# A change to a kernel

A Trainium2 kernel in raw Bass. Each change is traced through the code before it is run; then its result is given, and at the end why.

## The inputs

From the reference program:

~~~python
D_MODEL = 1024
BATCH = 1
SEQ = 512
DEPTH = 2
GRID_W = 64
CTX_LEN = 256
MLA_HEADS = 8
QK_NOPE = 64
QK_ROPE = 32
V_HEAD = 64
Q_LORA = 384
KV_LORA = 256
AXIS_ROPE = QK_ROPE // 2
ROPE_BASE = 10000.0
Q_BLOCK = 128
FNET_GROUPS = 4
FNET_GROUP_W = 64
FNET_W = FNET_GROUPS * FNET_GROUP_W
HYENA_W = 256
HYENA_CONV = 3
FILTER_EMB = 33
FILTER_ORDER = 64
DECAY_TARGET = 1e-2
FAST_DECAY_PCT = 0.3
SLOW_DECAY_PCT = 1.5
MLA_W = MLA_HEADS * V_HEAD
MIX_W = MLA_W + FNET_W + HYENA_W
OFF_Q = 0
OFF_KV = OFF_Q + Q_LORA
OFF_KR = OFF_KV + KV_LORA
OFF_F = OFF_KR + QK_ROPE
OFF_H = OFF_F + FNET_W
IN_W = OFF_H + 3 * HYENA_W
D_FF = 4 * D_MODEL
N_MOD = 6
EPS = 1e-6
N_MIXERS = 2
N_A_LAYERS = (DEPTH + 1) // 2
N_B_LAYERS = DEPTH // 2
HG_EXPAND = 128
HG_HEADS = D_MODEL // HG_EXPAND
HG_KDIM = HG_EXPAND
HG_VDIM = D_MODEL // HG_HEADS
HG_CHUNK = 32
ATT_HEAD_DIM = 128
ATT_HEADS = D_MODEL // ATT_HEAD_DIM
DILATED_GROUPS = ((128, 1), (512, 4), (2048, 16))
ROPE_THETA = 500000.0
def setup_inputs(seed=0):
    out = dict(first_inputs(seed))
    for name, value in second_inputs(seed + 1).items():
        if name != "x":
            out[name + "_2"] = value
    return out
def setup_inputs(seed=0):
    import zlib
    import numpy as np
    out = dict(_drawn_inputs(seed))
    spreads = {}
    factors = {'ctx': 3.389,
     'norm1_g': 2.864,
     'q_norm_g': 8.0,
     'kv_norm_g': 7.142,
     'hy_conv_b': 8.0,
     'hy_b1': 8.0,
     'hy_freq': 8.0,
     'hy_b2': 8.0}
    for name, (base, spread) in spreads.items():
        noise = np.random.default_rng([zlib.crc32(name.encode()), seed]).standard_normal(out[name].shape)
        drawn = base * np.exp(spread * noise) if base else spread * noise
        out[name] = jnp.asarray(drawn.astype(out[name].dtype))
    for name, factor in factors.items():
        out[name] = (out[name] * factor).astype(out[name].dtype)
    return out
~~~

## The kernel

This version passes the check below. Parts that the changes do not touch are left out, as marked.

~~~python
import itertools
import math
from contextlib import ExitStack, contextmanager
import numpy as np
import concourse.bass as bass
from concourse import mybir
F32 = mybir.dt.float32
F32R = mybir.dt.float32r
I32 = mybir.dt.int32
ALU = mybir.AluOpType
ACT = mybir.ActivationFunctionType
AX = mybir.AxisListType.X
P = 128
D = 1024
KD = D // P
LX, LC = 512, 256
T = LX + LC
X_COLS, C_COLS = (0, LX), (LX, T)
DEPTH = 2
EPS = 1e-6
HEADS, NOPE, ROPE, VDIM = 8, 64, 32, 64
QK = NOPE + ROPE
# ... lines 23 to 48 left out
    def __init__(self, nc, name, step=1):
        self.sem = nc.alloc_semaphore(name)
        self.step, self.start, self.sent = step, 0, 0
        self.turn = None
# ... lines 53 to 56 left out
    def at(self, n):
        value = (self.start + n) * self.step
        return value if self.turn is None else value + self.turn[0] * (self.turn[1] * self.step)
# ... lines 60 to 65 left out
class Signals:
# ... lines 67 to 92 left out
        self.landed = signal("landed", "tables_landed", 16)
# ... lines 94 to 116 left out
    def landing(self, name):
        return self.called(name, 16)
# ... lines 119 to 131 left out
    def stage(self, nc, own=False):
        before = list(self.named)
# ... lines 134 to 141 left out
    def loop(self, nc, n, **per_turn):
        before = {s: s.start for s in self.all()}
# ... lines 144 to 157 left out
    def __init__(self, ctx, nc, name, shape):
        self.hi = ctx.enter_context(nc.sbuf_tensor(name + "_hi", shape, F32R))
        self.lo = ctx.enter_context(nc.sbuf_tensor(name + "_lo", shape, F32R))
        self.parts = (self.hi, self.lo)
class SplitAt:
    def __init__(self, nc, name, shape, at):
        size = 4 * shape[1] * shape[2]
        self.hi = nc.alloc_sbuf_tensor_at(name + "_hi", shape, F32R, offset=at)
        self.lo = nc.alloc_sbuf_tensor_at(name + "_lo", shape, F32R, offset=at + size)
        self.parts = (self.hi, self.lo)
class Side:
    def __init__(self, w, s, c0, n, bias):
        self.w, self.s, self.c0, self.n, self.bias = w, s, c0, n, bias
class Unit:
    def __init__(self, src, kt, n, jobs):
        self.src, self.kt, self.n, self.jobs = src, kt, n, jobs
    def place(self, slot):
        return slot[:, 0:self.kt * self.n].rearrange("p (k n) -> p k n", k=self.kt)
    def pieces(self, slot):
        if not isinstance(self.src, tuple):
            return [(self.place(slot), self.src)]
        to = self.place(slot).rearrange("p k (s n) -> p s k n", s=2)
        return [(to[:, s], src) for s, src in enumerate(self.src)]
class Job:
    def __init__(self, w, a, acts, kt, m, n, engine, evac, kind="keep", hidden=None, dst=None, needs=(),
                 after=(), weights_first=True, square=None, where=None, make=None, taken=None, unit=None,
                 ready=None):
        self.where = where
        self.unit, self.ready = unit, ready or {}
        self.make, self.taken = make, taken
        self.w, self.a, self.acts, self.kt, self.m, self.n = w, a, acts, kt, m, n
        self.engine, self.evac, self.kind, self.hidden, self.dst = engine, evac, kind, hidden, dst
        self.needs, self.after, self.weights_first = needs, after, weights_first
        self.square, self.wide, self.sums, self.by_pool, self.slow = square, None, None, False, False
def cut(w, r0, r1, c0, n=UNIT, jobs=()):
    src = w[r0:r1, bass.ds(c0, n)].rearrange("(k p) n -> p k n", p=P)
# ... lines 194 to 197 left out
    for at in itertools.chain((BEFORE,), main):
# ... lines 199 to 213 left out
    def gpsimd(self, pool):
        yield from ()
class Region:
    def __init__(self, S, M, slots, banks):
        self.S, self.M, self.slots, self.banks = S, M, slots, banks
        self.jobs, self.units, self.sides, self.taken = [], [], [], {}
        self.landed, self.loaded = [0] * RING, M.loaded
        M.loaded = 0
        self.held, self.slot_turn = {}, -1
        self.group_of = {}
        self.count = {"act": 0, "dve": 0}
        self.halved, self.n_wide, self.n_sums, self.last_sums = {}, 0, 0, None
        self.n_split = self.n_square = self.turn = self.norms = self.norm_batches = self.posts = self.blocks_split = 0
# ... lines 227 to 263 left out
        self.banks, self.turn = banks, 0
# ... lines 265 to 274 left out
    def wait_done(self, eng, j):
        done = self.S.by_act if j.engine == "act" else self.S.by_dve
        eng.wait_ge(done.sem, done.at(j.nth))
    def sync(self, sp):
        S, M = self.S, self.M
# ... lines 280 to 287 left out
    def products(self, pe, j, k0, k1, base, share, cols=None, ready=None):
        S, M = self.S, self.M
# ... lines 290 to 339 left out
        S = self.S
# ... lines 341 to 352 left out
        S = self.S
# ... lines 354 to 368 left out
        S, M = self.S, self.M
# ... lines 370 to 381 left out
        S, M, unit = self.S, self.M, self.units[u]
        landed = S.weights[u % RING]
# ... lines 384 to 388 left out
        S, M = self.S, self.M
# ... lines 390 to 438 left out
        S, M, unit = self.S, self.M, self.units[u]
# ... lines 440 to 443 left out
        S, M = self.S, self.M
# ... lines 445 to 482 left out
        self.M.loaded = len(ahead)
# ... lines 484 to 503 left out
class NormThread(Thread):
    SUM_BANK = 7
    def __init__(self, R, src, a, b, width, scale, bias, split, start, squares, limit, gains=0, lag=1):
        self.S, self.M, self.src, self.a, self.b, self.width = R.S, R.M, src, a, b, width
        self.scale, self.bias, self.split, self.start, self.squares = scale, bias, split, start, squares
        self.limit, self.gains, self.lag = limit, gains, lag
        self.kk = 1024 // (b - a)
        self.n_batches = KD // self.kk
        self.first, self.batch0 = R.norms, R.norm_batches
        R.norms += 1
        R.norm_batches += self.n_batches if split else 0
        R.sides.append(self)
    def needs(self):
        return {i * self.kk: [(self.S["norm_lo"], self.batch0 + i + 1)] for i in range(self.n_batches)}
    def at(self, step):
        return self.start + min(self.lag + step, self.limit)
# ... lines 520 to 526 left out
        S, M, n = self.S, self.M, self.first
# ... lines 528 to 535 left out
        M, a, b = self.M, self.a, self.b
# ... lines 537 to 542 left out
        S = self.S
# ... lines 544 to 547 left out
    def high_parts(self, act, step, pace=0.5):
        S, a, b = self.S, self.a, self.b
        for i in range(self.n_batches):
# ... lines 551 to 561 left out
            act.activation(self.split.hi[:, ks, a:b], scr, ACT.Copy).then_inc(*S["norm_hi"].one)
    def product(self, dve, i):
        S, a, b = self.S, self.a, self.b
# ... lines 565 to 569 left out
        S = self.S
# ... lines 571 to 574 left out
        S, a, b = self.S, self.a, self.b
# ... lines 576 to 595 left out
    def __init__(self, R, sides, residual_at, *args):
        self.sides, self.wides, self.residual_at = sides, R.n_wide, residual_at
        super().__init__(R, *args)
# ... lines 599 to 601 left out
        S, M, n, a, b = self.S, self.M, self.first, self.a, self.b
# ... lines 603 to 616 left out
        S, M, a, b = self.S, self.M, self.a, self.b
# ... lines 618 to 634 left out
        S, M, a, b = self.S, self.M, self.a, self.b
# ... lines 636 to 652 left out
    def __init__(self, R, y, last, *args):
        self.y, self.last, self.sums = y, last, R.n_sums
        self.post = R.posts
        R.posts += 1
        super().__init__(R, *args)
# ... lines 658 to 660 left out
        S, M, n, a, b = self.S, self.M, self.post, self.a, self.b
# ... lines 662 to 675 left out
        S, M, n = self.S, self.M, self.post
# ... lines 677 to 689 left out
        S, M, n, a, b = self.S, self.M, self.post, self.a, self.b
# ... lines 691 to 702 left out
        S, M, n, a, b = self.S, self.M, self.post, self.a, self.b
# ... lines 704 to 711 left out
        S = self.S
# ... lines 713 to 715 left out
        S, n = self.S, self.post
# ... lines 717 to 735 left out
class LeaveThread(Thread):
    def __init__(self, R, B, dst, border, half, start):
        self.R, self.S, self.M, self.tok, self.dst, self.border, self.start = R, R.S, R.M, B.tokens, dst, border, start
        self.half = half
        self.items = [(2 * half + t, kh) for t in range(2) for kh in range(2)]
        self.banks = (0, 1, 2, 3) if half else (6,) * 4
        self.former = [R.taken[b] for b in self.banks] if half else []
        self.n0 = 4 * half
        R.sides.append(self)
    def engine(self, i):
        return "act" if i % 2 else "dve"
    def kept(self, eng, n):
# ... lines 748 to 751 left out
        S, M = self.S, self.M
        for i, ((t, kh), bank) in enumerate(zip(self.items, self.banks)):
# ... lines 754 to 764 left out
        S, M = self.S, self.M
# ... lines 766 to 768 left out
    def scalar(self, act):
        for i in (1, 3):
            yield self.start + i // 2
            to, src = self.keep(act, i)
            act.activation(to, src, ACT.Copy).then_inc(*self.S["left_by_act"].one)
    def vector(self, dve):
        for i in (0, 2):
            yield self.start + i // 2
            to, src = self.keep(dve, i)
            dve.tensor_copy(to, src).then_inc(*self.S["left_by_dve"].one)
    def sync(self, sp):
        S = self.S
# ... lines 781 to 787 left out
class SplitThread(Thread):
    def __init__(self, R, blocks, split, lo, hi, start, made=()):
        self.made = made
        self.S, self.blocks, self.split, self.lo, self.hi, self.start = R.S, blocks, split, lo, hi, start
        self.first = R.blocks_split
        R.blocks_split += len(blocks)
        R.sides.append(self)
    def needs(self):
        return {k: [(self.S["block_lo"], self.first + n + 1)] for n, (k, _) in enumerate(self.blocks)}
    def scalar(self, act):
# ... lines 798 to 800 left out
        for k, block in self.blocks:
            act.activation(self.split.hi[:, k, self.lo:self.hi], block, ACT.Copy).then_inc(*self.S["block_hi"].one)
    def vector(self, dve):
        S = self.S
# ... lines 805 to 809 left out
class SideThread(Thread):
    TURN_BANKS = (6, 5)
    WIDE = 512
    def __init__(self, R, plan, sw, sa, start, pitch, gains, lag=2, free=()):
        self.S, self.M, self.plan, self.sw, self.sa = R.S, R.M, plan, sw, sa
        self.gains, self.lag, self.free = gains, lag, free
        self.times, self.done = [start], [0]
        for side, _ in plan:
            self.times.append(self.times[-1] + pitch[side.n - 1])
            self.done.append(self.done[-1] + (KD - 1) * side.n)
        self.quiet = []
        R.sides += [self, SideStore(self)]
    def at(self, u, k):
        at = self.times[u] + (self.times[u + 1] - self.times[u]) * k / KD
        for a, b in self.quiet:
            at += b - a if at > a else 0
        return at
# ... lines 827 to 830 left out
    def sync(self, sp):
        S, n = self.S, 4 * len(self.plan)
        for i in range(n):
# ... lines 834 to 841 left out
            elif i >= 2:
                sp.wait_ge(S.side_step.sem, S.side_step.at(self.done[former] + (2 * r + 2) * self.plan[former][0].n))
# ... lines 844 to 847 left out
        S, M = self.S, self.M
# ... lines 849 to 860 left out
    def vector(self, dve):
        S, M = self.S, self.M
        for u, (side, _) in enumerate(self.plan):
            for k in range(KD):
# ... lines 865 to 871 left out
                for c in range(side.n):
# ... lines 873 to 877 left out
                    else:
                        dve.wait_ge(S.side_step.sem, S.side_step.at(self.done[u] + (k - 1) * side.n + c + 1))
# ... lines 880 to 884 left out
    def __init__(self, side):
        self.side = side
    def vector(self, dve):
        S, M, sides = self.side.S, self.side.M, self.side
# ... lines 889 to 915 left out
def norm(nc, S, M, src, kt, width, groups, out, scale, bias=None, split=None, k0=0, add=None, summed=None):
# ... lines 917 to 919 left out
    with S.stage(nc) as block:
        @block.scalar
        def _(act):
# ... lines 923 to 934 left out
            for k in range(kt if add is None else 0):
# ... lines 936 to 943 left out
                if split:
                    act.wait_ge(S.scaled.sem, S.scaled.at(k + 1))
                    act.activation(split.hi[:, k0 + k, lo:hi], M.f[:, k % 2, 0:w], ACT.Copy).then_inc(*S.hi.one)
# ... lines 947 to 999 left out
def px_cut(io, l, c0, jobs=()):
# ... lines 1001 to 1034 left out
def run_braided(nc, S, threads):
    with S.stage(nc, own=True) as block:
# ... lines 1037 to 1043 left out
        def _(act):
            braid([t.scalar(act) for t in threads])
        @block.vector
        def _(dve):
            braid([t.vector(dve) for t in threads])
        @block.gpsimd
        def _(pool):
            braid([t.gpsimd(pool) for t in threads])
class BankOwners:
    def __init__(self, M):
        self.M, self.owner = M, {}
    def claim(self, pe, bank, *freed):
        for sig, n in self.owner.pop(bank, ()):
            pe.wait_ge(sig.sem, sig.at(n))
        self.owner[bank] = freed
class MixerBuffers:
    def __init__(self, nc, S, M, io, l, base):
        self.nc, self.S, self.M, self.io, self.l = nc, S, M, io, l
        self.banks = BankOwners(M)
        self.last = l == DEPTH - 1
        self.per_head = 2 if self.last else 3
        def sb(name, shape, kb):
            return nc.alloc_sbuf_tensor_at(f"{name}{l}", shape, F32, offset=base + int(1024 * kb))
        self.wkv = sb("mx_wkv", [P, 2, HEADS, P], 0)
# ... lines 1068 to 1073 stand in the diff
        self.swap = sb("mx_swap", [P, P], 93)
        self.conv = sb("mx_conv", [P, 2, LX], 93.5)
        self.turned = sb("mx_roped", [P, LX], 97.5)
        self.chan = sb("mx_chan", [P, 2 * P], 88)
# ... lines 1078 to 1080 left out
        self.flat = M.ps[:, :, :].rearrange("p a b -> p (a b)")
    def tables(self, side, nt):
        def sb(name, shape, kb):
# ... lines 1084 to 1089 stand in the diff
        self.t_in, self.t_ch, self.t_tok, self.before = t_in, t_ch, t_tok, before
        self.tok = sb("mx_tok", [P, self.nt, 2, length], 64)
        self.ab = sb("mx_ab", [P, self.nt, 2, 2, P], 80)
        self.ch0 = before.ch0 + before.nt if before else 0
        self.f0 = before.f0 + 2 if before else 0
        self.landed = 1 + (before is not None)
    def sync(self, sp):
        X, S = self.X, self.X.S
        yield self.t_in
        if not self.before:
            sp.dma_start(X.chan[:, :], X.io["fnet_channels"]).then_inc(*S.landing("channels_landed").one)
        else:
            sp.wait_ge(S["fourier_acc"].sem, S["fourier_acc"].at(self.f0))
        sp.dma_start(self.tok[:, :, :, :], X.io[f"fnet_tokens_{self.length}"])\
            .then_inc(*S.landing("token_tables_landed").one)
    def tensor(self, pe):
        X, S, M, nt, lo = self.X, self.X.S, self.X.M, self.nt, self.lo
        yield self.t_ch
        if not self.before:
            pe.wait_ge(S.landing("channels_landed").sem, S.landing("channels_landed").at(1))
# ... lines 1110 to 1116 left out
        for f in range(2):
# ... lines 1118 to 1128 left out
            mm.then_inc(*S["fourier_acc"].one)
    def vector(self, dve):
        S, M = self.X.S, self.X.M
        yield self.t_ch + 0.5
        if self.before:
            dve.wait_ge(S["fourier_acc"].sem, S["fourier_acc"].at(self.f0))
# ... lines 1135 to 1138 left out
    def scalar(self, act):
        S, M = self.X.S, self.X.M
        for f in range(2):
            yield self.t_tok[f] + 1
            act.wait_ge(S["fourier_acc"].sem, S["fourier_acc"].at(self.f0 + f + 1))
            act.activation(M.p[:, 6 + f, self.lo:self.lo + self.length], M.ps[:, self.banks[f], 0:self.length],
                           ACT.Copy).then_inc(*S["fourier_out"].one)
class LatentThread(Thread):
    def __init__(self, X, t_kv, t_q):
        self.X, self.t_kv, self.t_q = X, t_kv, t_q
        groups = [X_COLS] if X.last else [X_COLS, C_COLS]
        M = X.M
        self.parts = [(3, 2, KV_LORA, [X_COLS, C_COLS], lambda i: M.f[:, i, :], (4, 5), M.rs[:, :], "kv_norm_g"),
                      (0, 3, Q_LORA, groups, lambda i: X.q_squares[:, i, :], (6, 7), M.sq[:, 0, :], "q_norm_g")]
    def scalar(self, act):
        X, S, M = self.X, self.X.S, self.X.M
        yield 0.1
        for k0, n, _, groups, squares, _, _, _ in self.parts:
            w = groups[-1][1]
            for i in range(n):
                act.activation(squares(i)[:, 0:w], M.p[:, k0 + i, 0:w], ACT.Square).then_inc(*S["latent_sq"].one)
        yield self.t_kv + 0.5
        act.preload_act_table_set("natural_log")
        for part, (_, _, width, groups, _, banks, rs, _) in enumerate(self.parts):
# ... lines 1163 to 1170 left out
    def tensor(self, pe):
        X, S, M = self.X, self.X.S, self.X.M
        done = 0
        for part, (_, n, _, groups, squares, banks, _, _) in enumerate(self.parts):
# ... lines 1175 to 1177 left out
            for i in range(n):
                done += 1
                pe.wait_ge(S["latent_sq"].sem, S["latent_sq"].at(done))
# ... lines 1181 to 1184 left out
    def vector(self, dve):
        X, S, M = self.X, self.X.S, self.X.M
        for part, (k0, n, _, groups, _, _, rs, gain) in enumerate(self.parts):
# ... lines 1188 to 1190 left out
            for i in range(n):
                c = M.p[:, k0 + i, 0:w]
                dve.scalar_tensor_tensor(c, c, M.col(gain, X.l, i), rs[:, 0:w], ALU.mult, ALU.mult)\
                    .then_inc(*S["latent"].one)
class ValueThread(Thread):
    BANKS = (2, 3, 4, 5)
    def __init__(self, X, t_in, start):
        self.X, self.t_in, self.start = X, t_in, start
    def sync(self, sp):
        X, S = self.X, self.X.S
        yield self.t_in
        src = X.io["w_ukv"][X.l].rearrange("(k p) (h n) -> p k h n", p=P, n=P)
        sp.dma_start(X.wkv[:, :, :, :], src).then_inc(*S.landing("w_ukv_landed").one)
    def tensor(self, pe):
        X, S, M = self.X, self.X.S, self.X.M
        yield self.start
        landed = S.landing("w_ukv_landed")
        pe.wait_ge(landed.sem, landed.at(1))
        pe.wait_ge(S["latent"].sem, S["latent"].at(2))
        for t in range(T // P):
            bank = self.BANKS[t % 4]
            X.banks.claim(pe, bank, (S["values_kept"], t + 1))
            for k in range(2):
                mm = pe.matmul(M.ps[:, bank, :], M.p[:, 3 + k, t * P:(t + 1) * P], X.wkv[:, k, :, NOPE:P],
                               start=k == 0, stop=k == 1)
            mm.then_inc(*S["values_acc"].one)
    def scalar(self, act):
        X, S, M = self.X, self.X.S, self.X.M
        for t in range(T // P):
            yield self.start + 1.8 * (t + 1)
            act.wait_ge(S["values_acc"].sem, S["values_acc"].at(t + 1))
            act.activation(X.v[:, t, :], M.ps[:, self.BANKS[t % 4], :], ACT.Copy).then_inc(*S["values_kept"].one)
class KeyRopeThread(Thread):
    BANK = 6
    def __init__(self, X, t_in, start):
        self.X, self.t_in, self.start = X, t_in, start
    def sync(self, sp):
        X, S = self.X, self.X.S
        yield self.t_in
        landed = S.landing("rope_landed")
        tables = X.io["rope_tables"]
        sp.dma_start(X.swap[:, :], X.io["rope_swap"]).then_inc(*landed.one)
        sp.dma_start(X.rope[NOPE:QK, :, :], tables[NOPE:QK]).then_inc(*landed.one)
        sp.dma_start(X.rope[QK:P, 1, :], tables[NOPE:QK, 1]).then_inc(*landed.one)
    def tensor(self, pe):
        X, S, M = self.X, self.X.S, self.X.M
        yield self.start
        landed = S.landing("rope_landed")
        pe.wait_ge(landed.sem, landed.at(3))
        X.banks.claim(pe, self.BANK, (S["key_rope_part"], 1))
        pe.matmul(M.ps[0:QK, self.BANK, :], X.swap[0:QK, 0:QK], M.p[0:QK, 5, 0:LX], start=True, stop=True)\
            .then_inc(*S["key_swapped"].one)
    def vector(self, dve):
        X, S, M = self.X, self.X.S, self.X.M
        yield self.start + 0.5
        r = slice(NOPE, QK)
        landed = S.landing("rope_landed")
        dve.wait_ge(landed.sem, landed.at(3))
        dve.wait_ge(S["key_swapped"].sem, S["key_swapped"].at(1))
        dve.tensor_tensor(X.turned[r, :], M.ps[r, self.BANK, :], X.rope[r, 1, :], ALU.mult)\
            .then_inc(*S["key_rope_part"].one)
# ... lines 1252 to 1313 stand in the diff
        X, S, M, h = self.X, self.X.S, self.X.M, self.head
        bank, q = self.banks[0], X.q[h % 2]
        scale = 1.0 / math.sqrt(QK)
# ... lines 1317 to 1323 stand in the diff
            dve.wait_ge(S["key_roped"].sem, S["key_roped"].at(4))
        part = S["head_rope_part"]
        dve.scalar_tensor_tensor(X.turned[r, :], M.ps[s, bank, :], scale, X.rope[s, 1, :], ALU.mult, ALU.mult)\
# ... lines 1327 to 1330 left out
        dve.tensor_tensor(q[r, 0:LX], q[r, 0:LX], X.turned[r, :], ALU.add).then_inc(*S["head_roped"].one)
class QueryWeights(Thread):
    def __init__(self, X, t_in):
        self.X, self.t_in = X, t_in
    def sync(self, sp):
        X, S = self.X, self.X.S
        yield self.t_in
        for k in range(3):
            src = X.io["w_uq"][X.l][k * P:(k + 1) * P, :].rearrange("p (h n) -> p h n", n=QK)
            sp.dma_start(X.wq[:, k, :, 0:QK], src).then_inc(*S.landing("w_uq_landed").one)
    def gpsimd(self, pool):
        X, S = self.X, self.X.S
        yield self.t_in + 1
        landed = S.landing("w_uq_landed")
# ... lines 1345 to 1347 left out
        for half in range(2):
            to, src = slice(8 * half, 8 * half + 8), slice(8 - 8 * half, 16 - 8 * half)
            o = pool.tensor_copy(halves(QK)[:, :, :, to], halves(NOPE)[:, :, :, src])
        o.then_inc(*S["w_uq_swapped"].one)
class AttendThread(Thread):
    S_BANK, T_BANK, Y_BANK = 0, 3, 5
    def __init__(self, X, start, width):
        self.X, self.start, self.width = X, start, width
        self.units = []
        for h in range(HEADS):
            self.units += [(h, i * 2 * P, 0, T) for i in range(2)] + ([] if X.last else [(h, LX, LX, LC)])
    def at(self, u, inside):
        return self.start + u * self.width + inside
# ... lines 1361 to 1363 left out
    def tensor(self, pe):
        X, S, M, units = self.X, self.X.S, self.X.M, self.units
        t_ps = X.flat[:, self.T_BANK * 512:self.T_BANK * 512 + T]
        def scores(u):
            h, q0, k0, w = units[u]
            if u == 0:
                for bank in (0, 1, 2):
                    X.banks.claim(pe, bank)
                pe.wait_ge(S["key_roped"].sem, S["key_roped"].at(4))
# ... lines 1373 to 1377 left out
            for i in range(2):
                a = 0
                while a < w:
                    at = i * w + a
                    n = min(w - a, 512 - at % 512)
                    mm = pe.matmul(X.flat[:, at:at + n], X.q[h % 2][0:QK, q0 + i * P:q0 + (i + 1) * P],
                                   X.k[h % 2][0:QK, k0 + a:k0 + a + n], start=True, stop=True)
                    a += n
            mm.then_inc(*S.scores.one)
        def turn(u, i):
            w = units[u][3]
            n = 2 * u + i
            pe.wait_ge(S.probs.sem, S.probs.at(n + 1))
            if n:
                pe.wait_ge(S.probs_t.sem, S.probs_t.at(n))
            else:
                for bank in (3, 4):
                    X.banks.claim(pe, bank)
# ... lines 1396 to 1398 left out
        def values(u):
            h, _, k0, w = units[u]
# ... lines 1401 to 1403 left out
            else:
                X.banks.claim(pe, self.Y_BANK)
# ... lines 1406 to 1420 left out
    def scalar(self, act):
        X, S, M, units = self.X, self.X.S, self.X.M, self.units
        t_ps = X.flat[:, self.T_BANK * 512:self.T_BANK * 512 + T]
        def keep(u, i):
# ... lines 1425 to 1428 left out
            if i == 0 and u == 1:
                act.wait_ge(S["fourier_acc"].sem, S["fourier_acc"].at(2 if X.last else 4))
            act.activation(X.probs[u % 2][:, 0:w // P, i * P:(i + 1) * P],
                           t_ps[:, 0:w].rearrange("p (k q) -> p k q", q=P), ACT.Copy).then_inc(*S.probs_t.one)
# ... lines 1433 to 1452 left out
    def vector(self, dve):
        X, S, M, units = self.X, self.X.S, self.X.M, self.units
# ... lines 1455 to 1468 left out
        def store(u):
# ... lines 1470 to 1472 left out
            if h >= 4 and u % X.per_head == 0 and h % 2 == 0:
                dve.wait_ge(S["hyena_out"].sem, S["hyena_out"].at(2 if X.last else 4))
# ... lines 1475 to 1488 left out
class HyenaThread(Thread):
    def __init__(self, X, sb, lo, length, t_in, t_conv, t_z, t_f, t_b, before=None):
        self.X, self.lo, self.length, self.nt, self.before = X, lo, length, length // P, before
# ... lines 1492 to 1506 left out
    def sync(self, sp):
        X, S = self.X, self.X.S
# ... lines 1509 to 1511 left out
        landed = S.landing("hyena_tables_landed")
# ... lines 1513 to 1515 left out
        sp.wait_ge(S["fourier_acc"].sem, S["fourier_acc"].at(2 if X.last else 4))
        if self.before:
            sp.wait_ge(S["hyena_mixed"].sem, S["hyena_mixed"].at(self.f0))
        sp.dma_start(self.kf[:, :, :, :], X.filters[X.l, self.length]).then_inc(*S.landing("hyena_kf_landed").one)
    def tensor(self, pe):
        X, S, M, nt, length = self.X, self.X.S, self.X.M, self.nt, self.length
# ... lines 1522 to 1529 left out
        for f in range(nt):
            yield self.t_f[f]
            bank = 6 + f % 2
            if f == 0:
                landed = S.landing("hyena_tables_landed")
                pe.wait_ge(landed.sem, landed.at(4 if self.before else 2))
# ... lines 1536 to 1555 left out
        S, M = self.X.S, self.X.M
# ... lines 1557 to 1565 left out
        X, S, M, n = self.X, self.X.S, self.X.M, self.length
# ... lines 1567 to 1573 left out
    def vector(self, dve):
        X, S, M = self.X, self.X.S, self.X.M
# ... lines 1576 to 1583 left out
        dve.wait_ge(S["fourier_acc"].sem, S["fourier_acc"].at(2 if X.last else 4))
# ... lines 1585 to 1592 left out
        for f in range(self.nt):
            yield self.t_f[f] + 3.5
            if f == 0:
                landed = S.landing("hyena_kf_landed")
                dve.wait_ge(landed.sem, landed.at(2 if self.before else 1))
                dve.wait_ge(S["fourier_acc"].sem, S["fourier_acc"].at(2 if X.last else 4))
# ... lines 1599 to 1604 left out
            k0, k1 = self.kf[:, f, 0, :], self.kf[:, f, 1, :]
# ... lines 1606 to 1627 left out
class AheadThread(Thread):
    def __init__(self, X, units, start, after=None):
        self.X, self.units, self.start, self.after = X, units, start, after
    def sync(self, sp):
        X = self.X
# ... lines 1633 to 1635 left out
        for u, unit in enumerate(self.units):
            for to, src in unit.pieces(X.M.ring[:, u, :]):
                sp.dma_start(to, src).then_inc(*X.S.weights[u].one)
        X.M.loaded = len(self.units)
def mixers(nc, S, M, io, l):
    with ExitStack() as ctx:
        base = (nc.sbuf_base + 31) // 32 * 32
        ctx.enter_context(nc.sbuf_tensor(f"mixer_slab{l}", [P, int(MIX_KB * 256)], F32))
        X = MixerBuffers(nc, S, M, io, l, base)
        X.base, X.heads, X.filters = base, [], M.filters
        both = not X.last
        T0, W = (54.0, 11.0) if both else (46.0, 10.5)
        fill = lambda u, inside=0: T0 + u * W + 6.7 + inside
        tables = X.tables("x", LX // P)
        fx = FourierThread(X, tables, 0, LX, (0, 1, 2, 3), 0, 0, (10.5, 17.4))
# ... lines 1651 to 1657 stand in the diff
                             [fill(7), fill(8)])
            some = X.tables("c", LC // P)
            fc = FourierThread(X, some, LX, LC, (6, 7), 17.5, 48.5, (50.5, 52), fx)
            hc = HyenaThread(X, some, LX, LC, (fill(9), fill(9, 1)), 28, fill(10), [fill(11), fill(11, 1.7)],
                             [fill(13), fill(13, 1.7)], hx)
            threads += [hx, fc, hc]
        else:
            threads.append(HyenaThread(X, tables, 0, LX, (3, 18), 13, fill(0),
                                       [fill(1), fill(1, 3.4), fill(3), fill(3, 3.4)], [fill(5), fill(7)]))
        threads.append(AheadThread(X, square_cuts(io["w_out"][l])[:2], 60))
        run_braided(nc, S, threads)
# ... lines 1669 to 1682 left out
        M.y = self.at("second_y", [P, KD, LX], 112)
        scr = self.at("second_scr", [P, 2, 1024], 128)
        M.scr = [scr[:, i, :] for i in range(2)]
        M.resets = self.at("resets", [P, LX], 136)
        M.causal = self.at("causal", [P, P], 138)
        self.rot_params = self.at("rot_params", [ROT, 2], 138.5)
        M.eps_ones = self.at("eps_ones", [P, P], 139)
        M.entry_gain = self.at("entry_gain", [P, KD], 139.5)
# ... lines 1691 to 1696 left out
    def at(self, name, shape, n, dtype=F32):
        return self.nc.alloc_sbuf_tensor_at(name, shape, dtype, offset=self.kb(n))
SIDES_IN, SIDES_LATE = range(4, 10), range(10, 12)
SIDE_PITCH = 5.4, 5.2
def first_layer(nc, S, M, io, l, B=None):
    last = l == DEPTH - 1
# ... lines 1703 to 1751 left out
    with ExitStack() as ctx:
# ... lines 1753 to 1766 left out
        else:
            sw = ctx.enter_context(nc.sbuf_tensor("side_w0", [P, 2, 2, wide], F32))
            more = ctx.enter_context(nc.sbuf_tensor("side_a0", [P, 2, wide], F32))
# ... lines 1770 to 1857 left out
class RotaryTableThread(Thread):
    def __init__(self, R, B, io, start, free):
        self.S, self.M, self.B, self.io, self.start, self.free = R.S, R.M, B, io, start, free
        R.sides.append(self)
    def sync(self, sp):
# ... lines 1863 to 1866 left out
        sp.dma_start(B.positions[:, :], io["positions_2"].to_broadcast([ROT, LX])).then_inc(*S.landing("positions_landed").one)
        sp.dma_start(B.rot_params[:, :], io["rot_params"]).then_inc(*S.landing("positions_landed").one)
        sp.dma_start(M.resets[:, :], io["chunk_resets"]).then_inc(*S.landing("chunk_tables_landed").one)
        sp.dma_start(M.causal[:, :], io["chunk_causal"]).then_inc(*S.landing("chunk_tables_landed").one)
# ... lines 1871 to 1901 left out
class RecurrenceThread(Thread):
    N_CHUNKS = LX // CHUNK
    def __init__(self, R, B, n, jobs, mix, tail):
        self.R, self.S, self.M, self.B, self.n, self.jobs, self.mix, self.tail = R, R.S, R.M, B, n, jobs, mix, tail
        self.former = [R.taken[b] for b in range(3, BANKS) if n == 0 and b in R.taken]
        self.norms = R.norms
        R.sides.append(self)
# ... lines 1909 to 1965 left out
    def high_part(self, act, n):
        S, B = self.S, self.B
        act.wait_ge(S["rec_y"].sem, S["rec_y"].at(n + 1))
        act.activation(self.mix.hi[:, n, :], B.rn, ACT.Copy).then_inc(*S["rec_hi"].one)
    def sigmoid(self, act, i, to):
# ... lines 1971 to 1974 left out
        act.activation(to, self.M.ps[:, j.bank, :], ACT.Sigmoid).then_inc(*S["rec_sig"].one)
    def scalar(self, act):
# ... lines 1977 to 1996 left out
        act.activation(B.ket, M.ps[:, 3, :], ACT.Copy).then_inc(*S["rec_ket"].one)
# ... lines 1998 to 2072 left out
    def __init__(self, nc, M, at):
        names = ("sg", "kk", "b", "eb", "nb", "ke", "qs", "gs")
        made = [nc.alloc_sbuf_tensor_at("r_" + n, [P, LX], F32, offset=at + 2048 * i) for i, n in enumerate(names)]
        self.sg, self.kk, self.b, self.eb, self.nb, self.ke, self.qs, self.gs = (m[:, :] for m in made)
        self.st = nc.alloc_sbuf_tensor_at("r_st", [P, LX // CHUNK, P], F32, offset=at + 2048 * len(names))
        f, sq = (t[:, :, :].rearrange("p a b -> p (a b)") for t in (M.f, M.sq))
        self.sqs, self.rn, self.vf = (f[:, i * LX:(i + 1) * LX] for i in range(3))
        self.at, self.ket, self.v = (sq[:, i * LX:(i + 1) * LX] for i in range(3))
# ... lines 2081 to 2110 left out
class DilatedThread(Thread):
    STEPS, ITEMS = 6, 4
    def __init__(self, R, B, n, ends, k_jobs, following):
        self.R, self.S, self.M, self.B, self.n, self.ends, self.k_jobs = R, R.S, R.M, B, n, ends, k_jobs
        self.following = following
        self.s_ps = R.M.ps[:, 3:5, :].rearrange("p a b -> p (a b)")[:, 0:T]
        self.t_ps = R.M.ps[:, 5:7, :].rearrange("p a b -> p (a b)")[:, 0:T]
        self.y_ps = R.M.ps[:, 7, :]
        self.former = [R.taken[b] for b in range(3, BANKS) if n == 0 and b in R.taken]
        R.sides.append(self)
    def at(self, u, inside=0):
        ends = self.following if self.following else [self.ends[-1]] * self.STEPS
        return ends[u] + (0 if self.following else inside)
# ... lines 2124 to 2172 left out
    def scalar(self, act):
        S, M, base = self.S, self.M, self.n * self.ITEMS
        for u in range(self.ITEMS + 1):
            yield self.at(u)
            if u >= 1:
                i = u - 1
                act.wait_ge(S.turned.sem, S.turned.at(base + i + 1))
                act.activation(M.sq[:, i % 2, :], self.t_ps, ACT.Copy).then_inc(*S.probs_t.one)
# ... lines 2181 to 2213 left out
    def __init__(self, attended):
        self.attended = attended
# ... lines 2216 to 2220 left out
    def __init__(self, attended):
        self.attended = attended
# ... lines 2223 to 2239 left out
    def __init__(self, R, dst, src, start):
        self.R, self.dst, self.src, self.start, self.batches = R, dst, src, start, R.norm_batches
        R.sides.append(self)
# ... lines 2243 to 2248 left out
    def __init__(self, nc, at, v_at, mask_at):
        def sb(name, shape, offset):
            return nc.alloc_sbuf_tensor_at("d_" + name, shape, F32, offset=offset)
        size = 2 * GROUPS2 * LX * 4
        self.qk = [sb(f"qk{b}", [P, 2 * GROUPS2, LX], at + b * size) for b in range(2)]
        self.vf = sb("vf", [P, 2, LX], at + 2 * size)
        self.swp = sb("swp", [ROT, 2, LX], at + 2 * size + 4096)
        self.v = [sb(f"v{b}", [P, GROUPS2, 4, P], v_at + b * 6144) for b in range(2)]
        self.masks = sb("masks", [P, 4 * LX + 2 * P], mask_at)
def dilated(R, io, h, B, normed):
# ... lines 2259 to 2308 left out
    last = []
# ... lines 2310 to 2322 left out
def second_network(nc, S, M, io, R, B, entered):
# ... lines 2324 to 2368 left out
    def ffn(l, normed):
# ... lines 2370 to 2424 left out
        threads = []
# ... lines 2426 to 2454 left out
class Memory:
    def __init__(self, nc, ctx):
        def sb(name, shape, dt=F32):
            return ctx.enter_context(nc.sbuf_tensor(name, shape, dt))
# ... lines 2459 to 2507 left out
    def gpsimd(self, pool):
        S, M = self.X.S, self.X.M
        yield -3
        pool.memset(self.rows[:, :, :], 0.0).then_inc(*S["rows_cleared"].one)
        pool.memset(M.ones[:, :], 1.0)
        pool.memset(M.eps[:, :], EPS)
        pool.memset(M.eps_squared[:, :], EPS * EPS)
        pool.memset(M.nmax[:, :], 0.0).then_inc(*S["constants"].one)
# ... lines 2516 to 2558 left out
    def __init__(self, X, rows, start, pitch, n):
        self.X, self.rows, self.start, self.pitch, self.n = X, rows, start, pitch, n
    def at(self, u):
        return self.start + u * self.pitch
# ... lines 2563 to 2622 left out
    def __init__(self, X, start):
        self.X, self.start = X, start
# ... lines 2625 to 2643 left out
    def __init__(self, X, lb, start):
        self.X, self.lb, self.start = X, lb, start
# ... lines 2646 to 2665 left out
    def __init__(self, X, start, pitch):
        self.X, self.start, self.pitch = X, start, pitch
        M = X.M
        self.tok = [t[:, :, :].rearrange("p a n -> p (a n)")[:, 0:D] for t in (M.f, M.sq)]
# ... lines 2670 to 2714 left out
    def __init__(self, nc, ctx, S, io, length):
        nt = length // P
        self.length, self.nt, self.io, self.S = length, nt, io, S
        sb = lambda name, shape: ctx.enter_context(nc.sbuf_tensor(f"{name}{length}", shape, F32))
        self.emb, self.decay = sb("emb", [EMB, length]), sb("decay", [P, nt, 2 * HY])
        self.tk = sb("tk", [P, nt, 2, length // 2])
        self.emb_landed, self.landed = S.landing(f"filter_emb_{length}"), S.landing(f"filter_tables_{length}")
# ... lines 2722 to 2858 left out
    def __init__(self, S, M, io):
        self.S, self.M, self.io, self.banks = S, M, io, BankOwners(M)
class StoredThread(Thread):
    def __init__(self, X, at, n):
        self.X, self.at, self.n = X, at, n
# ... lines 2864 to 2981 left out
~~~

## The check

Each version is built for the chip and then run in the instruction-level simulator with its race detector on. The run must end, and the outputs must be finite and agree with the reference within bounds. A version can fail by a data race, a semaphore race, a deadlock, NaN or inf, wrong values, a read of memory that it has not written, or a refusal by the build. The simulator fills memory that was never written with NaN and refuses most reads of bytes that still belong to an earlier tile.

## Change 1, to the kernel above

~~~diff
--- before.py
+++ after.py
@@ -1068,6 +1068,7 @@
         self.wq = sb("mx_wq", [P, 3, HEADS, P], 8)
         self.q = [sb(f"mx_q{b}_", [P, T], 20 + 6 * b) for b in range(2)]
         self.k = [sb(f"mx_k{b}_", [P, T], 23 + 6 * b) for b in range(2)]
+        self.k.append(nc.alloc_sbuf_tensor_at(f"mx_k2_{l}", [P, T], F32, offset=M.slab + THIRD_KEY))
         self.v = sb("mx_v", [P, T // P, HEADS * VDIM], 32)
         self.q_squares = sb("mx_qsq", [P, 3, T], 32)
         self.rope = sb("mx_rope", [P, 2, LX], 89)
@@ -1084,6 +1085,7 @@
             return self.nc.alloc_sbuf_tensor_at(f"{name}{self.l}{side}", shape, F32, offset=self.base + int(1024 * kb))
         return sb
 MIX_KB = 99.5
+THIRD_KEY = 44 * 1024
 class FourierThread(Thread):
     def __init__(self, X, sb, lo, length, banks, t_in, t_ch, t_tok, before=None):
         self.X, self.lo, self.length, self.nt, self.banks = X, lo, length, length // P, banks
@@ -1252,62 +1254,87 @@
         key = M.p[r, 5, 0:LX]
         dve.tensor_tensor(key, key, X.rope[r, 0, :], ALU.mult).then_inc(*S["key_rope_part"].one)
         dve.wait_ge(S["key_rope_part"].sem, S["key_rope_part"].at(2))
-        for k in X.k:
+        for k in X.k[:2]:
             dve.tensor_tensor(k[r, 0:LX], key, X.turned[r, :], ALU.add).then_inc(*S["key_roped"].one)
             dve.tensor_copy(k[r, LX:T], M.p[r, 5, LX:T]).then_inc(*S["key_roped"].one)
+class ThirdKeyThread(Thread):
+    def __init__(self, X, start):
+        self.X, self.start = X, start
+    def gpsimd(self, pool):
+        X, S = self.X, self.X.S
+        r = slice(NOPE, QK)
+        yield self.start
+        pool.wait_ge(S["key_roped"].sem, S["key_roped"].at(2))
+        pool.wait_ge(S["fourier_acc"].sem, S["fourier_acc"].at(2))
+        pool.tensor_copy(X.k[2][r, :], X.k[0][r, :]).then_inc(*S["third_key_roped"].one)
 class HeadThread(Thread):
     def __init__(self, X, head, start, banks):
         self.X, self.head, self.start, self.banks = X, head, start, banks
-        self.n_act = 3 if X.last else 4
+        self.keys = head % 2 == 0
+        kept, accs = ((5, 1) if X.last else (6, 2)), ((3, 1) if X.last else (3, 2))
+        before = lambda n: head // 2 * sum(n) + head % 2 * n[0]
+        self.kept, self.n_kept = before(kept), kept[head % 2]
+        self.accs = before(accs)
         X.heads.append(self)
     def needs(self):
         S, h = self.X.S, self.head
-        return [(S["head_kept"], self.n_act * (h + 1)), (S["head_roped"], h + 1)]
+        more = [(S["third_key_roped"], 1)] if h == 2 else []
+        return [(S["head_kept"], self.kept + self.n_kept), (S["head_roped"], h + 1)] + more
     def freed(self, eng):
         X = self.X
         if self.head >= 2:
             eng.wait_ge(X.S.scores.sem, X.S.scores.at(X.per_head * (self.head - 1)))
+    def key_part(self, pe, bank, a, b):
+        X, M, h = self.X, self.X.M, self.head
+        for k in range(2):
+            mm = pe.matmul(M.ps[:, bank, 0:b - a], X.wkv[:, k, h:h + 2, 0:NOPE], M.p[:, 3 + k, a:b], start=k == 0,
+                           stop=k == 1)
+        return mm
     def tensor(self, pe):
         X, S, M, h = self.X, self.X.S, self.X.M, self.head
         a, b, c = self.banks
-        done = self.n_act * h
         yield self.start
         if h == 0:
             pe.wait_ge(S["latent"].sem, S["latent"].at(5))
             pe.wait_ge(S["w_uq_swapped"].sem, S["w_uq_swapped"].at(1))
-        X.banks.claim(pe, a, (S["head_kept"], done + 1), (S["head_rope_part"], 2 * h + 2))
+        X.banks.claim(pe, a, (S["head_kept"], self.kept + 1), (S["head_rope_part"], 2 * h + 2))
         for k in range(3):
             mm = pe.matmul(M.ps[:, a, :], X.wq[:, k, h, :], M.p[:, k, 0:LX], start=k == 0, stop=k == 2)
         mm.then_inc(*S["head_acc"].one)
-        X.banks.claim(pe, b, (S["head_kept"], done + 2))
-        for k in range(2):
-            mm = pe.matmul(M.ps[0:NOPE, b, :], X.wkv[:, k, h, 0:NOPE], M.p[:, 3 + k, 0:LX], start=k == 0, stop=k == 1)
-        mm.then_inc(*S["head_acc"].one)
-        X.banks.claim(pe, c, (S["head_kept"], done + self.n_act))
-        for k in range(2):
-            mm = pe.matmul(M.ps[0:NOPE, c, 0:LC], X.wkv[:, k, h, 0:NOPE], M.p[:, 3 + k, LX:T], start=k == 0,
-                           stop=k == 1)
+        if self.keys:
+            X.banks.claim(pe, b, (S["head_kept"], self.kept + 3))
+            self.key_part(pe, b, 0, LX).then_inc(*S["head_acc"].one)
+        if self.keys or not X.last:
+            X.banks.claim(pe, c, (S["head_kept"], self.kept + self.n_kept))
+        if self.keys:
+            mm = self.key_part(pe, c, LX, T)
         if not X.last:
             for k in range(3):
                 mm = pe.matmul(M.ps[0:QK, c, LC:2 * LC], X.wq[:, k, h, 0:QK], M.p[:, k, LX:T], start=k == 0,
                                stop=k == 2)
-        mm.then_inc(*S["head_acc"].one)
+        if self.keys or not X.last:
+            mm.then_inc(*S["head_acc"].one)
     def scalar(self, act):
         X, S, M, h = self.X, self.X.S, self.X.M, self.head
         a, b, c = self.banks
-        q, k = X.q[h % 2], X.k[h % 2]
+        q, keys = X.q[h % 2], [X.k[h % 3], X.k[(h + 1) % 3]]
         kept = S["head_kept"]
         scale = 1.0 / math.sqrt(QK)
         yield self.start + 2.7
         self.freed(act)
-        act.wait_ge(S["head_acc"].sem, S["head_acc"].at(3 * h + 1))
+        act.wait_ge(S["head_acc"].sem, S["head_acc"].at(self.accs + 1))
         act.activation(q[0:NOPE, 0:LX], M.ps[0:NOPE, a, :], ACT.Copy, scale=scale).then_inc(*kept.one)
-        yield self.start + 4.5
-        act.wait_ge(S["head_acc"].sem, S["head_acc"].at(3 * h + 2))
-        act.activation(k[0:NOPE, 0:LX], M.ps[0:NOPE, b, :], ACT.Copy).then_inc(*kept.one)
-        yield self.start + 6.5
-        act.wait_ge(S["head_acc"].sem, S["head_acc"].at(3 * h + 3))
-        act.activation(k[0:NOPE, LX:T], M.ps[0:NOPE, c, 0:LC], ACT.Copy).then_inc(*kept.one)
+        if self.keys:
+            yield self.start + 4.5
+            act.wait_ge(S["head_acc"].sem, S["head_acc"].at(self.accs + 2))
+            for n, k in enumerate(keys):
+                act.activation(k[0:NOPE, 0:LX], M.ps[n * NOPE:(n + 1) * NOPE, b, :], ACT.Copy).then_inc(*kept.one)
+        yield self.start + (6.5 if self.keys else 4.5)
+        if self.keys or not X.last:
+            act.wait_ge(S["head_acc"].sem, S["head_acc"].at(self.accs + (3 if self.keys else 2)))
+        if self.keys:
+            for n, k in enumerate(keys):
+                act.activation(k[0:NOPE, LX:T], M.ps[n * NOPE:(n + 1) * NOPE, c, 0:LC], ACT.Copy).then_inc(*kept.one)
         if not X.last:
             act.activation(q[0:QK, LX:T], M.ps[0:QK, c, LC:2 * LC], ACT.Copy, scale=scale).then_inc(*kept.one)
     def vector(self, dve):
@@ -1317,7 +1344,7 @@
         r, s = slice(NOPE, QK), slice(QK, P)
         yield self.start + 2.7
         self.freed(dve)
-        dve.wait_ge(S["head_acc"].sem, S["head_acc"].at(3 * h + 1))
+        dve.wait_ge(S["head_acc"].sem, S["head_acc"].at(self.accs + 1))
         if h:
             dve.wait_ge(S["head_roped"].sem, S["head_roped"].at(h))
         else:
@@ -1651,7 +1678,8 @@
         threads = [fx, ValueThread(X, 1, 24.3), QueryWeights(X, 2), KeyRopeThread(X, 1.5, 34.6), LatentThread(X, 4, 6.6)]
         starts = [35.5, 42] + [fill(X.per_head * (j - 1)) for j in range(2, HEADS)]
         for j, at in enumerate(starts):
-            threads.append(HeadThread(X, j, at, (3, 4, 5) if j == 0 else (6, 7, 6)))
+            threads.append(HeadThread(X, j, at, (3, 4, 5) if j == 0 else ((6, 7, 6) if j % 2 == 0 else (6, 7, 7))))
+        threads.append(ThirdKeyThread(X, 40))
         threads.append(AttendThread(X, T0, W))
         if both:
             hx = HyenaThread(X, tables, 0, LX, (3, 18), 13, fill(0), [fill(u) for u in (1, 2, 4, 5)],
~~~

### Trace

1. Hunks in order.
 - `MixerBuffers`: appends `self.k[2]`, [128, 768] fp32, 3072 bytes per partition at `M.slab + THIRD_KEY`.
 - `THIRD_KEY = 44 * 1024`.
 - `KeyRopeThread`: its loop is cut to `X.k[:2]`. New `ThirdKeyThread` on GpSimd copies rows 64:96 from `k[0]` to `k[2]` and raises `third_key_roped`.
 - `HeadThread`: even heads compute keys for two heads into 128 PSUM partitions and write `X.k[h % 3]` and `X.k[(h + 1) % 3]`. New counts for `head_kept` and `head_acc`.
 - `HeadThread.vector`: the wait becomes `self.accs + 1`.
 - `mixers`: odd heads get banks (6, 7, 7), and the new thread is added.

2. Is `k[2]` in clean memory? The owner of `M.slab + 45056` is in left-out lines. The GpSimd copy waits for `fourier_acc` at 2 before its first write. ACT's rows 0:64 of `k[2]` are first written by head 2, after `freed` waits for `scores` at `per_head * 1`, 3 or 2. The printed lines show no other user of that address, so no fault follows here.

3. Rope rows. DVE raises `key_roped` to 1 and 2 for `k[0]`, then 3 and 4 for `k[1]`. All four are from DVE, whose queue the Trainium skill calls strict FIFO, so value 2 names the two `k[0]` writes. The copy reads and writes SBUF only, legal on GpSimd, and both sides start at partition 64. Rows 64:96 of `k[0]` have both column ranges written by then. Head 2's `needs` adds `third_key_roped` at 1. Later writes by ACT to keys cover rows 0:64 only, so the copied rows stay intact.

4. Operand shapes. `X.wkv[:, k, h:h + 2, 0:NOPE]` is [128, 2, 64], 128 stationary columns; the largest `h` is 6, so heads 6:8 fit. Bank b receives 512 fp32 columns, one bank; bank c receives 256. ACT reads partitions 0:64 for n=0 and 64:128 for n=1, and writes 0:64. The starts are quadrant boundaries, and the passing DVE code also moves partitions, from `s` at 96 to `r` at 64. Key columns occupy 0:256 of bank c and the context queries 256:512. The key group is complete before the query group's first matmul clears the bits, so no later accumulation is lost.

5. Counts, first layer. An even head keeps q, two x keys, two context keys and the context q: 6. An odd head keeps q and context q: 2. `before((6, 2))` gives 0, 6, 8, 14, 16, ... 24, 30 for heads 0 to 7. Accumulations are 3 and 2: 0, 3, 5, 8, 10, ... 15, 18. Last layer: 5 and 1 kept, 3 and 1 accumulated. Head 2 starts at 6 and 4 there. Head 3 in the first layer waits at 8+1 and 8+2 for its two accumulations, matching its two increments. These counts agree with the printed increments.

6. PSUM banks. Head 2 claims 6 with kept 9 and the rope part, 7 with kept 11, then 6 again, which waits for the earlier pair; bank 6 is then owned until kept 14. Head 3's products in bank 6 come on PE behind a wait for 14, and those in bank 7 behind a wait for 11, when both x-key copies are done. In the last layer an odd head skips b and c on PE and ACT alike. The ACT wait for c sits under the same condition as the increment. No cycle appears in these waits.

7. Who reads the keys under the new indices? The writers are:
 - Head 0: head 0 in `k[0]`, head 1 in `k[1]`.
 - Head 2: head 2 in `k[2]`, head 3 in `k[0]`.
 - Head 4: head 4 in `k[1]`, head 5 in `k[2]`.
 - Head 6: head 6 in `k[0]`, head 7 in `k[1]`.
 
 The printed reader in `AttendThread.tensor` is `X.k[h % 2][0:QK, k0 + a:k0 + a + n]`. It lies between the hunks at 1317 and 1651, so the change leaves it as it is. Does another name redirect it? `X.k` is a three-entry list and nothing printed remaps it.

8. Reader by hand. Heads 0 and 1 read `k[0]` and `k[1]`, correct. Head 2 reads `k[0]`. Its needs require `head_kept` at 14 (first layer) or 11 (last), so head 3's nope keys are already there. Query 2 is scored against key 3. The bytes are finite and the rope rows are shared by all heads, so no NaN arises. Head 3 reads `k[1]`, holding head 1's keys or already head 4's. Head 4 reads `k[0]`, head 3's. Head 5 reads `k[1]`, head 4's. Heads 6 and 7 read correct slots again. Four of eight heads attend with another head's keys in both layers.

9. Is there also a race? Head 4's ACT writes `k[1]` after `scores` reaches `per_head * 3`, which covers heads 0 to 2 only. Head 3 still reads `k[1]` in units 9 to 11, or 6 and 7 in the last layer. With the three-slot indices this wait would suffice; with the stale reader it does not by itself. Other orders may exist: PE products issued before head 4's projection are covered by ACT's `head_acc` wait, since matmuls complete in order, and later score units reuse banks 0 to 2 after softmax work on ACT. Those waits and yields are left out. The same pattern recurs at head 6 against head 5. A race is possible, not established.

10. Could the wrong pairing stay within the bounds? Softmax over the wrong head's keys changes the attention weights for heads 2 to 5, half of the MLA output width. The input scaling makes `q_norm_g` and `kv_norm_g` 8.0 and 7.142 times larger, so scores are not negligible and the softmax depends on the keys.

11. Weighing. Counts, banks, shapes and the rope copy hold. The unchanged `h % 2` in the score matmul is certain to read a wrong head's key for head 2, in every schedule. The overwrite of `k[1]` under head 3's reads depends on unprinted waits, and is the main rival because a race would stop the run sooner. The forecast is finite wrong outputs.

Verdict before the run: it gives wrong values (chance of passing: 3 in 100).

### Result

The version was refused by the build.

~~~text
AssertionError: matmul: the stationary operand (lhsT) lowers to [[2048, 128], [128, 2], [1, 64]], which must be a [K, M] pattern with exactly one free dimension (got 3 dims including the partition dim); slice or rearrange lhsT so its free dims merge (the compiler back end: "RHS AP can only have one free dimension")
  line 1042, in _: braid([t.tensor(pe) for t in threads])
  line 1034, in braid: first[0] = next(first[1], None)
  line 1306, in tensor: self.key_part(pe, b, 0, LX).then_inc(*S["head_acc"].one)
  line 1290, in key_part: mm = pe.matmul(M.ps[:, bank, 0:b - a], X.wkv[:, k, h:h + 2, 0:NOPE], M.p[:, 3 + k, a:b], start=k == 0,
~~~

## Trying a fix

The message refuses the stationary operand of `key_part`, `X.wkv[:, k, h:h + 2, 0:NOPE]`. `wkv` is [128, 2, 8, 128], so a partition holds 2048 elements; two heads are 128 elements apart and each gives 64, hence `[128, 2], [1, 64]`, two free dimensions where one is allowed. The value columns stand between the two key halves. Step 4 counted 128 columns but not their spacing; the change's pairing `h:h + 2` set it off. The repair can put neighbouring heads' key columns side by side. The load can do that: keys and values in separate halves, which also keeps the value product whole. Steps 7 and 8 found a second fault behind this one: the score product still reads `X.k[h % 2]`, while the writers place head `h` in slot `h % 3`.

~~~diff
--- before.py
+++ after.py
@@ -1065,5 +1065,5 @@
         def sb(name, shape, kb):
             return nc.alloc_sbuf_tensor_at(f"{name}{l}", shape, F32, offset=base + int(1024 * kb))
-        self.wkv = sb("mx_wkv", [P, 2, HEADS, P], 0)
+        self.wkv = sb("mx_wkv", [P, 2, 2, HEADS * NOPE], 0)
         self.wq = sb("mx_wq", [P, 3, HEADS, P], 8)
         self.q = [sb(f"mx_q{b}_", [P, T], 20 + 6 * b) for b in range(2)]
@@ -1202,11 +1202,14 @@
         X, S = self.X, self.X.S
         yield self.t_in
-        src = X.io["w_ukv"][X.l].rearrange("(k p) (h n) -> p k h n", p=P, n=P)
-        sp.dma_start(X.wkv[:, :, :, :], src).then_inc(*S.landing("w_ukv_landed").one)
+        for k in range(2):
+            src = X.io["w_ukv"][X.l][k * P:(k + 1) * P, :].rearrange("p (h n) -> p h n", n=P)
+            for s in range(2):
+                to = X.wkv[:, k, s, :].rearrange("p (h n) -> p h n", n=NOPE)
+                sp.dma_start(to, src[:, :, s * NOPE:(s + 1) * NOPE]).then_inc(*S.landing("w_ukv_landed").one)
     def tensor(self, pe):
         X, S, M = self.X, self.X.S, self.X.M
         yield self.start
         landed = S.landing("w_ukv_landed")
-        pe.wait_ge(landed.sem, landed.at(1))
+        pe.wait_ge(landed.sem, landed.at(4))
         pe.wait_ge(S["latent"].sem, S["latent"].at(2))
         for t in range(T // P):
@@ -1214,5 +1217,5 @@
             X.banks.claim(pe, bank, (S["values_kept"], t + 1))
             for k in range(2):
-                mm = pe.matmul(M.ps[:, bank, :], M.p[:, 3 + k, t * P:(t + 1) * P], X.wkv[:, k, :, NOPE:P],
+                mm = pe.matmul(M.ps[:, bank, :], M.p[:, 3 + k, t * P:(t + 1) * P], X.wkv[:, k, 1, :],
                                start=k == 0, stop=k == 1)
             mm.then_inc(*S["values_acc"].one)
@@ -1288,5 +1291,5 @@
         X, M, h = self.X, self.X.M, self.head
         for k in range(2):
-            mm = pe.matmul(M.ps[:, bank, 0:b - a], X.wkv[:, k, h:h + 2, 0:NOPE], M.p[:, 3 + k, a:b], start=k == 0,
+            mm = pe.matmul(M.ps[:, bank, 0:b - a], X.wkv[:, k, 0, h * NOPE:(h + 2) * NOPE], M.p[:, 3 + k, a:b], start=k == 0,
                            stop=k == 1)
         return mm
@@ -1409,5 +1412,5 @@
                     n = min(w - a, 512 - at % 512)
                     mm = pe.matmul(X.flat[:, at:at + n], X.q[h % 2][0:QK, q0 + i * P:q0 + (i + 1) * P],
-                                   X.k[h % 2][0:QK, k0 + a:k0 + a + n], start=True, stop=True)
+                                   X.k[h % 3][0:QK, k0 + a:k0 + a + n], start=True, stop=True)
                     a += n
             mm.then_inc(*S.scores.one)
~~~

The key slice becomes 128 consecutive elements, one free dimension, and the value slice 512 elements in the same head order. `wkv` keeps its 8 KiB per partition. Four loads now raise `w_ukv_landed`, and the wait counts all four. With `h % 3` every head reads its own key, and the waits on `scores` cover each slot's last reader. The remaining risk is the memory at `M.slab + THIRD_KEY`, whose other users are in left-out lines, or an unprinted use of `wkv`. Chance of passing: 77 in 100.

The patched version failed with a data race.

~~~text
RaceCondition: Serialization hazard (Pool instruction with Q7 core 4 reading SBUF partitions 64-79 then Pool instruction with Q7 core 0 reading SBUF partitions 64-79): the earlier instruction is Pool instruction #11 and engine Pool is only synchronized with Pool instructions through #9 when the current instruction issues; two Q7 cores both reading, or both writing, the same 16 SBUF partitions at the same time can corrupt data and hang the Pool engine (seen on trn2 hardware). Make the Pool engine wait for the earlier instruction's completion before it issues the current one.
Earlier instruction:
I-3959 :  PL TensorCopy out=[dt.float32@mx_wq0_1991_set+104:[[3072, 128], [128, 24], [16, 2], [1, 8]]] in=[dt.float32@mx_wq0_1991_set+64:[[3072, 128], [128, 24], [16, 2], [1, 8]]]  update:S[w_uq_swapped]++1
Current instruction:
[cut]
~~~

### A second try, on top of the first

The refused operand is gone: the build passed and the run reached another fault, which the build error had hidden. The earlier instruction, Pool #11, is the second half of `QueryWeights.gpsimd`: it covers 128 partitions from 0, so Q7 core 4 reads 64-79, and it raises `w_uq_swapped`. The current instruction is cut in the message; core 0 on 64-79 fits the copy in `ThirdKeyThread`, whose operands start at `NOPE`, 64. That copy waits for `key_roped` and `fourier_acc` at 2, counts raised neither by Pool nor behind a wait for `w_uq_swapped`, so Pool is known complete only through #9, and queue order does not hold the cores apart. The added copy set it off. It needs a wait for `w_uq_swapped` at 1. As a precaution Pool also waits for `third_key_roped`.

~~~diff
--- before.py
+++ after.py
@@ -1268,7 +1268,9 @@
         r = slice(NOPE, QK)
         yield self.start
+        pool.wait_ge(S["w_uq_swapped"].sem, S["w_uq_swapped"].at(1))
         pool.wait_ge(S["key_roped"].sem, S["key_roped"].at(2))
         pool.wait_ge(S["fourier_acc"].sem, S["fourier_acc"].at(2))
         pool.tensor_copy(X.k[2][r, :], X.k[0][r, :]).then_inc(*S["third_key_roped"].one)
+        pool.wait_ge(S["third_key_roped"].sem, S["third_key_roped"].at(1))
 class HeadThread(Thread):
     def __init__(self, X, head, start, banks):
~~~

`QueryWeights` is placed at time 3 and the copy at 40, so the increment precedes its wait in the Pool queue and cannot block it. Once #11 is complete, every core has also finished #10. The second wait follows the copy that raises its semaphore, so later Pool work cannot meet it. What remains is the unprinted ownership of `M.slab + THIRD_KEY`, a race that the stop at this message may still hide, and the values themselves. Chance of passing: 80 in 100.

The patched version passed the check.

The run confirms the patch under the check; the patched version was not run on a chip. It cures the refused operand, the reader's index and the Pool hazard, and keeps the third key slot and the paired key products. Pool gives up starting the copy before the second `QueryWeights` copy completes. No run tested alone the switch to `h % 3`. The first try's message cut its current instruction, so that it was this copy is inferred from the partitions, and the pass with the added waits fits that.

## Why change 1 failed

The first rule comes from the message: a stationary operand has exactly one free dimension. Before the change the single head index in `X.wkv[:, k, h, 0:NOPE]` left one run of 64.

The second rule concerns Pool. A compute instruction's Q7 cores are counted from its operand's start partition, so one that starts at 64 gives core 0 the partitions that core 4 serves in one starting at 0. Two cores both reading, or both writing, the same 16 partitions at once are a real hazard on trn2. The Trainium skill's page "GPSIMD Engine Reference" says that each core starts the next instruction once its own share is done, so queue order is no barrier; the message asks that Pool wait for the earlier instruction's completion. Before the change the printed lines held no Pool copy starting at 64 behind `QueryWeights`.

On a chip. The build refuses this version, so no program exists and nothing reaches a chip.

The trace in hindsight. Step 4 went wrong. It wrote that the operand "is [128, 2, 64], 128 stationary columns" and tested only the column count and the range of `h`. The accepted `X.wkv[:, k, :, NOPE:P]` has two free dims as well, but it is the moving operand of the value matmul, so it licenses nothing for lhsT.

Step 3 called the copy legal on GpSimd and noted that both sides start at partition 64, but did not ask which Q7 core serves those partitions, nor which Pool instruction runs just before. The first try's run showed that this was a fault.

Step 2 rested "no fault follows here" on the printed lines alone. The owner of `M.slab + THIRD_KEY` is still not printed, but the patched version passed with the address unchanged, so the check found no conflict there.

Steps 7 and 8 found a real mismatch: scores read `X.k[h % 2]` while keys are written by `h % 3`. The build stopped before it could act, and the tries mended it, so neither its wrong values nor step 9's overwrite was run. Step 11 repeated step 4's error when it wrote that the shapes hold, and step 3's when it wrote that the rope copy holds, so its forecast of finite wrong outputs left out a refusal by the build and the Pool hazard behind it.

To carry over. When a change widens a matmul's stationary slice across an outer index, write out its [step, count] pairs from the tensor's declared shape and check that the free dims merge into one. A moving operand with two free dims that builds does not show that lhsT may have them. When a change adds a Pool instruction, compare its start partition with those of the Pool instructions before and after it, and where different cores meet the same partitions, see that the later instruction waits for the earlier one's completion.
